# A change to a kernel

A Trainium2 kernel in Tile. Each change is traced through the code before it is run; then its result is given, and at the end why.

## The inputs

From the reference program:

~~~python
D_MODEL = 1024
BATCH = 1
SEQ = 512
DEPTH = 2
DEC_BATCH = 8
DEC_SEQ = 16
PAST_LEN = 512
CHUNK = 64
N_META = 16
Q_BLOCK = 128
EPS = 1e-6
N_AB = (DEPTH + 1) // 2
N_CD = DEPTH // 2
MIX_WIDTH = D_MODEL
S5_WIDTH = D_MODEL // 2
S5_GROUP = 16
G_A = S5_WIDTH // S5_GROUP
P_A = 64
DH_B = 64
H_B = D_MODEL // 256
DV_B = 2 * DH_B
DIFF_QK = H_B * 2 * DH_B
DIFF_V = H_B * DV_B
DH_C = 64
H_C = D_MODEL // 128
FOX_W = H_C * DH_C
FOX_BIAS = 3.0
H_D = D_MODEL // 128
NOPE_D = 64
ROPE_D = 32
V_D = 64
Q_LORA = 3 * D_MODEL // 8
KV_LORA = D_MODEL // 4
ROPE_THETA = 10000.0
D_FF = 256 * ((8 * D_MODEL // 3 + 255) // 256)
AB_IN = S5_WIDTH + 2 * DIFF_QK + DIFF_V
AB_SPLITS = (S5_WIDTH, S5_WIDTH + DIFF_QK, S5_WIDTH + 2 * DIFF_QK)
CD_IN = 3 * FOX_W + H_C + Q_LORA + KV_LORA + ROPE_D
CD_SPLITS = (FOX_W, 2 * FOX_W, 3 * FOX_W, 3 * FOX_W + H_C, 3 * FOX_W + H_C + Q_LORA, 3 * FOX_W + H_C + Q_LORA + KV_LORA)
kernel_name = 'hybrid_streaming_encoder_step'
~~~

The reference program's inputs, by name, type and shape:

~~~text
x_prompt: float32 [1, 512, 1024]
x_sample: float32 [8, 16, 1024]
state_s5_re: float32 [1, 8, 32, 64]
state_s5_im: float32 [1, 8, 32, 64]
cache_diff_k: float32 [1, 8, 512, 4, 128]
cache_diff_v: float32 [1, 8, 512, 4, 128]
cache_fox_k: float32 [1, 8, 512, 8, 64]
cache_fox_v: float32 [1, 8, 512, 8, 64]
cache_fox_logf: float32 [1, 8, 512, 8]
cache_mla_ckv: float32 [1, 8, 512, 256]
cache_mla_kpe: float32 [1, 8, 512, 32]
meta_tokens: float32 [16, 1024]
ffn_norm: float32 [2, 2, 1024]
ffn_w_in: float32 [2, 2, 1024, 5632]
ffn_w_out: float32 [2, 2, 2816, 1024]
mix_norm: float32 [2, 1024]
ab_w_in: float32 [1, 1024, 2048]
ab_w_out: float32 [1, 1024, 1024]
s5_a_re: float32 [1, 32, 64]
s5_a_im: float32 [1, 32, 64]
s5_log_step: float32 [1, 32]
s5_b_re: float32 [1, 32, 64, 16]
s5_b_im: float32 [1, 32, 64, 16]
s5_c_re: float32 [1, 32, 16, 64]
s5_c_im: float32 [1, 32, 16, 64]
s5_d: float32 [1, 512]
s5_glu_w: float32 [1, 512, 512]
s5_glu_b: float32 [1, 512]
diff_q_norm: float32 [1, 64]
diff_k_norm: float32 [1, 64]
diff_lam: float32 [1, 4, 64]
diff_sub_norm: float32 [1, 128]
cd_w_in: float32 [1, 1024, 2216]
cd_w_out: float32 [1, 1024, 1024]
fox_q_norm: float32 [1, 64]
fox_k_norm: float32 [1, 64]
fox_f_bias: float32 [1, 8]
mla_q_a_norm: float32 [1, 384]
mla_q_b: float32 [1, 384, 768]
mla_kv_a_norm: float32 [1, 256]
mla_kv_b: float32 [1, 256, 1024]
mla_q_norm: float32 [1, 96]
mla_k_norm: float32 [1, 96]
~~~

## The kernel

This version passes the check below. Parts that the changes do not touch are left out, as marked.

~~~python
import math
from contextlib import ExitStack
from itertools import chain, islice
import numpy as np
import concourse.bass as bass
import concourse.tile as tile
from concourse import mybir
F = mybir.dt.float32
R = mybir.dt.float32r
I32 = mybir.dt.int32
AF = mybir.ActivationFunctionType
OP = mybir.AluOpType
# ... lines 13 to 15 left out
T = 656
# ... lines 17 to 39 left out
PC = _layout(("gain", 48), ("are", 16), ("aim", 16), ("ls", 16), ("d", 16), ("glub", 4), ("sub", 1),
# ... lines 41 to 86 left out
def prepare(i):
# ... lines 88 to 95 left out
    o["xT"] = x.T.reshape(8, 128, T).transpose(1, 0, 2)
# ... lines 97 to 134 left out
    put("gain", g.reshape(6, 8, 128).transpose(2, 0, 1))
# ... lines 136 to 139 left out
    put("d", np.tile(i["s5_d"][0].reshape(16, 32).T, (4, 1)))
    put("glub", i["s5_glu_b"][0].reshape(4, 128).T)
# ... lines 142 to 164 left out
OUTS = {
    "yT": (128, 8, T), "s5": (128, 2, 16, 9), "dk": (T, 512), "dv": (T, 512), "fk": (T, 512), "fv": (T, 512),
    "lf": (T, 8), "ckv": (T, 256), "kpe": (T, 32),
# ... lines 168 to 210 left out
def wait(n):
    for _ in range(n):
        yield
def run(g):
    for _ in g:
        pass
class Kern:
# ... lines 218 to 247 left out
    def split(self, hi, lo, src, scale=None):
        nc = self.nc
        if scale is None:
            nc.scalar.copy(hi, src)
            nc.vector.tensor_tensor(lo, src, hi.bitcast(F), op=OP.subtract)
        else:
            nc.scalar.activation(hi, src, AF.Copy, scale=scale)
            nc.vector.scalar_tensor_tensor(lo, src, scale, hi.bitcast(F), op0=OP.mult, op1=OP.subtract)
# ... lines 256 to 285 left out
    def wload3(self, ap, n, pool=None, tag="w"):
# ... lines 287 to 292 left out
        self.split(hi[:p, :n], lo[:p, :n], raw)
# ... lines 294 to 303 left out
    def open_h(self, gi):
        self.gain = self.p["gain"][:, gi * 8:gi * 8 + 8]
        self.h = [self.hp.tile([128, 8, T], R, name="h" + x, tag="h" + x) for x in "hl"]
        self.ss = self.hp.tile([128, T], F, name="ss", tag="ss")
    def chunk(self, k, place):
        self.square(k, place)
        self.split(self.h[0][:, k], self.h[1][:, k], self.x[:, k], scale=self.gain[:, k:k + 1])
    def spare(self, k):
        return self.tp.tile([128, T], F, name="sq", tag=("us", "gs")[k % 2])
    def square(self, k, place):
        nc = self.nc
        nc.scalar.activation(place if k else self.ss, self.x[:, k], AF.Square)
        if k:
            nc.vector.tensor_tensor(self.ss, self.ss, place, op=OP.add)
    def first_tokens(self):
        self.hm = self.hp.tile([128, 8, 32], F, name="hm")
        self.nc.vector.tensor_tensor(self.hm, self.x[:, :, 0:32],
                                     self.gain[:, :, None].to_broadcast([128, 8, 32]), op=OP.mult)
    def stats(self, rows=True):
# ... lines 323 to 333 left out
        rt = self.hp.tile([128, 6], F, name="rt", tag="rt", bufs=2)
# ... lines 335 to 338 left out
        rs = (self.htp or self.hp).tile([128, T], F, name="rs", tag="rs")
        for t0, t1, c0, c1 in ((0, 4, 0, 400), (4, 6, 400, 656)):
# ... lines 341 to 345 left out
            nc.scalar.copy(rs[:, c0:c1], p[:, :c1 - c0])
        self.rs = rs
# ... lines 348 to 365 left out
    def open_sums(self):
        self.ns = 0
        places = []
        if self.rk:
            for _ in range(2):
                t = self.rk.tile([128, 2048], R, name="hrow", tag="row")
                places += [t[:, T * i:T * i + T] for i in range(3)]
        n = 12 - len(places)
        t = self.htp.tile([128, n, T], R, name="ht", tag="ht")
        places += [t[:, i] for i in range(n)]
        self.hT = [[(p[:, :HB], p[:, HB:]) for p in places[4 * i:4 * i + 4]] for i in range(3)]
        self.t4 = [self.gp.tile([128, T], F, name="t4" + x, tag="g" + x) for x in "hl"]
# ... lines 378 to 381 left out
    def ffn_sum(self, j):
# ... lines 383 to 385 left out
        ge, go = self.gain[:, 2 * j:2 * j + 1], self.gain[:, 2 * j + 1:2 * j + 2]
        a, b = slice(0, HB), slice(HB, T)
        t1 = self.tp.tile([128, HB], F, name="t1", tag="p1", bufs=1)
        v.tensor_tensor(t1, xe[:, b], xe[:, a], op=OP.subtract)
        self.split(*self.hT[0][j], t1, scale=ge)
        e2 = self.tp.tile([128, HB], F, name="e2", tag="u2", bufs=1)
        nc.scalar.activation(e2, xe[:, b], AF.Copy, scale=ge)
        t3 = self.tp.tile([128, T], F, name="t3", tag="gs")[:, :HB]
        v.scalar_tensor_tensor(t3, xo[:, b], go, e2, op0=OP.mult, op1=OP.subtract)
        t2 = self.tp.tile([128, T], F, name="t2", tag="us")[:, :HB]
        v.scalar_tensor_tensor(t2, xe[:, a], ge, t3, op0=OP.mult, op1=OP.add)
        self.split(*self.hT[1][j], t2)
        self.split(*self.hT[2][j], t3)
        t4 = self.t4[j // 2][:, HB * (j % 2):HB * (j % 2) + HB]
        v.scalar_tensor_tensor(t4, xo[:, a], go, t2, op0=OP.mult, op1=OP.subtract)
    def ffn_sums4(self):
        for j in range(4):
            self.split(self.h[0][:, 2 * j, HB:], self.h[1][:, 2 * j, HB:], self.t4[j // 2][:, HB * (j % 2):HB * (j % 2) + HB])
    def ffn(self, li, gi, last=False, beside=iter(()), w0=None, groups=(5, 5, 4, 4, 4), plain=2, ready=False, then=None):
# ... lines 405 to 407 left out
        if not ready:
            self.open_h(gi)
            for k in range(8):
                self.split(self.h[0][:, k], self.h[1][:, k], self.x[:, k], scale=self.gain[:, k:k + 1])
# ... lines 412 to 414 left out
        A, B = slice(0, HB), slice(HB, T)
# ... lines 416 to 419 left out
        tile = lambda tag: self.tp.tile([128, T], F, name=tag, tag=tag)
# ... lines 421 to 429 left out
        def simple(f):
            ps = []
            for i in range(2):
                w = w0[i] if w0 and not f else self.wload(wi[li, f, :, 1024 * i:1024 * i + 1024], 1024)
# ... lines 434 to 436 left out
                if f == 0 and i == 1 - ready:
                    if not ready:
                        for c in range(8):
                            self.square(c, self.spare(c))
# ... lines 441 to 444 left out
            for p, t in zip(ps, (gs, us)):
                for b, c in enumerate((A, B)):
                    v.tensor_tensor(t[:, c], p[b][:, A], self.rs[:, c], op=OP.mult)
# ... lines 448 to 450 left out
        def put(us):
            G.append([self.gp.tile([128, T], R, name="g" + x, tag="g" + x) for x in "hl"])
            self.split(*G[-1], us)
        def prep_x(f):
# ... lines 455 to 463 left out
            self.split(x[0][:, q0], x[1][:, q0], g[:, q0])
            self.split(x[0][:, q1], x[1][:, q1], u[:, q0])
            w["A11"], w["S1"] = [[t[:, q] for t in x] for q in (q0, q1)]
        def prep_y(f):
# ... lines 468 to 471 left out
            self.split(x[0][:, :1024], x[1][:, :1024], g[:, :1024])
            w["S2"], w["A12"] = [[t[:, q] for t in x] for q in (q0, q1)]
        def prep_z(f):
# ... lines 475 to 477 left out
            w["S3"] = [self.wx.tile([128, 512], R, name="wz" + x, tag="wz" + x) for x in "hl"]
            self.split(*w["S3"], w["z"])
        def prep_v(f):
            w = W[f]
            x = [self.wx.tile([128, 1024], R, name="wv" + x, tag="wv" + x) for x in "hl"]
            self.split(*x, w["u"])
            w["S4"], w["A22"] = [[t[:, q] for t in x] for q in (q0, q1)]
        def head(f, nxt):
            w, s = W[f], S.setdefault(f, {})
            o = S.get(f - 1)
            rs = self.rs
            prep_z(f)
            a = s["a"] = self.bank("a")
            product(w["A11"], block(0, A), a)
            p1 = self.tp.tile([128, HB], F, name="p1", tag="p1", bufs=1)
            nc.scalar.copy(p1, a[:, A])
            c = s["c"] = self.bank("c")
            product(w["S1"], T1, c)
            p5 = self.tp.tile([128, HB], F, name="p5", tag="p5", bufs=1)
            nc.scalar.copy(p5, c[:, A])
            if o:
                tail(f - 1)
            if nxt:
                prep_x(f + 1)
            product(w["S2"], T2, a, start=False)
            u2 = s["u2"] = self.tp.tile([128, HB], F, name="u2", tag="u2", bufs=1)
            nc.scalar.copy(u2, a[:, A])
            prep_v(f)
            d = self.bank("d")
            product(w["A12"], block(1, A), d)
            gs = s["gs"] = tile("gs")
            v.tensor_tensor(gs[:, A], d[:, A], p1, op=OP.add)
            if o:
                v.tensor_tensor(o["us"], o["us"], o["gs"], op=OP.mult)
                put(o["us"])
            if nxt:
                prep_y(f + 1)
            product(w["S3"], T3, a, start=False)
            us = s["us"] = tile("us")
            v.tensor_tensor(us[:, B], a[:, A], p5, op=OP.add)
            v.tensor_tensor(us[:, B], us[:, B], rs[:, B], op=OP.mult)
        def tail(f):
            w, s = W.pop(f), S[f]
            rs = self.rs
            product(w["A22"], T4, s["a"], start=False)
            v.tensor_tensor(s["us"][:, A], s["a"][:, A], rs[:, A], op=OP.mult)
            product(w["S4"], block(1, B), s["c"], start=False)
            gs = s["gs"]
            v.tensor_tensor(gs[:, B], s["c"][:, A], s["u2"], op=OP.add)
            v.tensor_tensor(gs, gs, rs, op=OP.mult)
            nc.scalar.activation(gs, gs, AF.Silu)
        def wout(f0, gs, f=None):
            n = len(gs)
            for o in range(8):
                w = self.wload(wo[li, :, o, f0 * 128:(f0 + n) * 128], n * 128)
                p = [self.bank("dw"[o % 2]) for _ in range(2)]
                for k in range(n):
                    self.unit_k(w, gs[k], k, p, k == 0, k == n - 1)
                for b, c in enumerate((A, B)):
                    v.scalar_tensor_tensor(self.x[:, o, c], p[b][:, A], 0.5, self.x[:, o, c], op0=OP.mult, op1=OP.add)
                if then and f0 + n == 22:
                    then(o)
                if last and f0 + n == 22:
                    nc.sync.dma_start(self.io["o_yT"][:, o], self.x[:, o])
            if f:
                prep_x(f)
                prep_y(f)
        for f in range(plain):
            simple(f)
            self.ffn_sums(4 * (f + 1) // plain)
        self.ffn_sums4()
        prep_x(plain)
        prep_y(plain)
        ends = [sum(groups[:i + 1]) for i in range(len(groups))]
        f0 = 0
        for f in range(plain, 22):
            out = f in ends
            head(f, f < 21 and not out)
            next(beside, None)
            if out:
                wout(f0, G[:f - f0], f + 1 if f < 21 else None)
                del G[:f - f0]
                f0 = f
        tail(21)
        v.tensor_tensor(S[21]["us"], S[21]["us"], S[21]["gs"], op=OP.mult)
        put(S[21]["us"])
        wout(f0, G)
    def project(self, src, width, ps, first=False):
        h = self.h
        quarters = width == 512
        ps += self.accs()
        for kp in range(4):
            hi, lo, raw = self.wload3(src[kp], 2 * width)
            for kk in range(2):
                k = 2 * kp + kk
                c = slice(kk * width, kk * width + width)
                if quarters:
                    for j in range(4):
                        w = slice(kk * width + 128 * j, kk * width + 128 * j + 128)
                        self.nc.tensor.matmul(ps[0][32 * j:32 * j + 32, :128], self.hm[:, k], raw[:, w], start=k == 0,
                                              stop=k == 7)
                for t, (s, n) in list(enumerate(TILES))[quarters:]:
                    self.mm3(ps[t][:n, :width], (h[0][:, k, s:s + n], h[1][:, k, s:s + n]),
                             (hi[:, c], lo[:, c]), k == 0, k == 7)
                if k == 5 and first:
                    self.stats(False)
                yield
    def evacuate(self, ps, width):
        return list(self.evacuated(ps, width))
    def evacuated(self, ps, width):
        for t, (s, n) in enumerate(TILES):
            a = self.av.tile([128, 512], F, name="a", tag="a")
            a, p, r = (a[:, :128], ps[t][:, :128], self.rt[:, 0:1]) if t == 0 and width == 512 else (
                a[:n, :width], ps[t][:n, :width], self.rt[:n, t:t + 1])
            if t % 2 and self.share:
                self.nc.vector.tensor_scalar(a, p, r, None, op0=OP.mult)
            else:
                self.nc.scalar.activation(a, p, AF.Copy, scale=r)
            yield a
    def put_rows(self, out, t, a):
        s, n = TILES[t]
        if t:
            self.nc.sync.dma_start(out[s:s + n], a)
            return
        for j in range(4):
            self.nc.sync.dma_start(out[0:16, 128 * j:128 * j + 128], a[32 * j:32 * j + 16])
    def project_qk(self, src, gain, out, put):
        nc = self.nc
        ps = []
        def finish():
            a = self.evacuate(ps, 512)
            yield
            st = self.sm.tile([128, 6, 8], F, name="qk_st", tag="qk_st", bufs=2)
            nc.vector.memset(st[:, 0], 1.0)
            groups = lambda x: x.rearrange("p (g d) -> p g d", d=64)
            for t in range(6):
                n, w = a[t].shape
                sq = self.ap.tile([128, 512], F, name="qk_sq", tag="sq", bufs=1)[:n, :w]
                nc.scalar.activation(sq, a[t], AF.Square)
                nc.vector.tensor_reduce(st[:n, t, 0:w // 64], groups(sq), op=OP.add, axis=AX.X)
            v = self.sm.tile([128, 48], F, name="qk_v", tag="qk_v", bufs=1)
            nc.vector.tensor_scalar(v, st.rearrange("p a b -> p (a b)"), 1.0 / 64, EPS, op0=OP.mult, op1=OP.add)
            r = self.sm.tile([128, 6, 8], F, name="qk_r", tag="qk_r", bufs=2)
            self.rsqrt(r.rearrange("p a b -> p (a b)"), v, [128, 48])
            for t in range(6):
                n, w = a[t].shape
                av, g = groups(a[t]), w // 64
                nc.vector.tensor_tensor(av, av, r[:n, t, 0:g, None].to_broadcast([n, g, 64]), op=OP.mult)
                if gain is not None:
                    nc.gpsimd.tensor_tensor(av, av, gain[:n, None, :].to_broadcast([n, g, 64]), op=OP.mult)
                    self.put_rows(out, t, a[t])
            for t, (s, n) in enumerate(TILES):
                yield
                b = self.btile()
                bv = b.rearrange("p (c k) -> p c k", c=4)
                if t:
                    for c in range(4):
                        nc.tensor.transpose(bv[:, c, :n], a[t][:n, c * 128:c * 128 + 128], self.ident[:n, :n])
                else:
                    nc.tensor.transpose(b[:, :128], a[0], self.ident)
                    bv = b[:, :128].rearrange("p (c k) -> p c k", c=4)
                put(t, s, n, bv[:, :, :n])
            yield
        return self.project(src, 512, ps), 8, finish()
    def put_k(self, t, s, n, b):
        nc = self.nc
# ... lines 644 to 652 left out
    def put_q(self, scale):
        nc = self.nc
        def put(t, s, n, b):
            for hf in range(2):
                r, o = slice(64 * hf, 64 * hf + 64), slice(64 - 64 * hf, 128 - 64 * hf)
                if t in (0, 5):
# ... lines 659 to 661 left out
                    nc.scalar.activation(out, i, AF.Copy, scale=scale[r])
                else:
                    hi, lo = (self.qS[x, :, hf, s - 16:s - 16 + n] for x in (r, o))
                    nc.scalar.activation(hi, b[r], AF.Copy, scale=scale[r])
                    nc.vector.scalar_tensor_tensor(lo, b[r], scale[r], hi.bitcast(F), op0=OP.mult, op1=OP.subtract)
# ... lines 667 to 677 left out
    def put_v(self, out):
        yield from wait(3)
# ... lines 680 to 704 left out
    def s5_prep(self, pool):
# ... lines 706 to 717 left out
        nc.scalar.activation(self.s5_r4, lre, AF.Exp, scale=4.0)
# ... lines 719 to 755 left out
        self.split(th, self.s5_tl, t2)
        self.s5_th = th.bitcast(F)
    def s5_tables(self, pool, e):
# ... lines 759 to 788 left out
        nc.scalar.activation(f0, self.ca["slot"], AF.Copy, scale=self.s5_th[:, th])
# ... lines 790 to 795 left out
        for n, x in (("cos", f2), ("sin", f0)):
            c = sub(n)
            nc.scalar.activation(c[:, 0:133], x, AF.Sin, scale=2.0 * PI_LIM)
# ... lines 799 to 872 left out
    def s5_glu(self, pool, G, out):
# ... lines 874 to 877 left out
        for jh, j2 in halves:
            gh.append([pool.tile([128, 4, hb], R, name=f"glu_{jh}{i}") for i in "hl"])
            for c in range(4):
                raw = pool.tile([128, 2, NS], F, name="glu_g", tag="glu_g", bufs=2)
                nc.sync.dma_start(raw, G[c, :, j2])
                self.split(gh[jh][0][:, c], gh[jh][1][:, c], raw.rearrange("p j s -> p (j s)"))
            yield
        c5 = lambda t: t[:, :, 133:].rearrange("p j (s k) -> p j s k", k=5)[:, :, :, 0:4]
        for o in range(4):
            w = self.wload(self.io["gluw"][o], 512)
            mo = pool.tile([128, T], F, name="glu_o", tag="glu_o", bufs=2)
# ... lines 889 to 903 left out
    def s5_u(self, us):
# ... lines 905 to 907 left out
        for c in range(4):
# ... lines 909 to 918 left out
            rs = self.rs
            per = lambda a: a.rearrange("p (b i) -> p i b", i=4)
            for d, b, s0, s1, r0 in ((slice(0, 82), 0, 0, 328, 0), (slice(82, 132), 1, 0, 200, 328)):
                nc.vector.tensor_tensor(u[:, :, d], per(p[:, b, s0:s1]), per(rs[:, r0:r0 + s1 - s0]), op=OP.mult)
            nc.vector.tensor_tensor(u[:, :, 133:].rearrange("p i (s k) -> p i s k", k=5)[:, :, :, 0:4],
                                    p[:, 1, 200:328].rearrange("p (s k i) -> p i s k", k=4, i=4),
                                    rs[:, NP:].rearrange("p (s k i) -> p i s k", k=4, i=4), op=OP.mult)
# ... lines 926 to 928 left out
    def kload(self, ap, new):
# ... lines 930 to 933 left out
        self.split(v(hi)[:, :, :512], v(lo)[:, :, :512], raw[:, :1024].rearrange("p (c k) -> p c k", c=2))
# ... lines 935 to 937 left out
    def exp_rows(self, S, mn, f=None):
# ... lines 939 to 942 left out
        nc.scalar.activation(S, S, AF.Exp, bias=mn, scale=-1.0, accum_out=l)
# ... lines 944 to 973 left out
    def row_values(self, at, b, S, V, vn, right, scale, done):
# ... lines 975 to 1000 left out
        if scale is None:
            nc.scalar.copy(Os, O)
        else:
            nc.scalar.activation(Os, O, AF.Copy, scale=scale)
# ... lines 1005 to 1083 left out
    def diff_prompt(self, h, at, lamneg, gain):
# ... lines 1085 to 1111 left out
        def values():
            yield from self.prompt_pv(at, [P], st["v"], self.mo[:, 4 + h, 16:528])
            yield
            yield from self.sub_norm(at, gain, (h,), (1, 2, 3, 4))
            yield
        return scores(), values()
    def sub_norm(self, at, gain, heads, tiles):
# ... lines 1119 to 1123 left out
        for i, h in enumerate(heads):
            sq = at.tile([128, 512], F, name="sn_sq", tag="sn_sq", bufs=1)[:, :s1 - s0]
            nc.scalar.activation(sq, self.mo[:, 4 + h, s0:s1], AF.Square)
            for j, t in enumerate(tiles):
                s, n = TILES[t]
                c = i * nt + j
                nc.tensor.matmul(p[:n, c:c + 1], sq[:, s - s0:s - s0 + n], self.ones, start=c == 0, stop=c == w - 1,
# ... lines 1131 to 1136 left out
        yield from wait(3)
        for i, h in enumerate(heads):
# ... lines 1139 to 1145 left out
            nc.vector.scalar_tensor_tensor(m, m, gain, p, op0=OP.mult, op1=OP.mult)
    def out_take(self, c):
        self.split(self.mh[0][:, c], self.mh[1][:, c], self.mo[:, c])
        self.nc.sync.dma_start(self.mo[:, c], self.dram["X"][:, c])
    def out_project(self, src, stages, between):
# ... lines 1151 to 1162 left out
        for chunks, g, n in stages:
            run(weave((products(chunks), 2 * len(chunks)), (g, n)))
        self.x = self.mo
        between()
        for o in range(8):
# ... lines 1168 to 1174 left out
            self.chunk(o, self.qb.rearrange("p c a b -> p (c a b)")[:, :T])
    def out_start(self, pool):
        self.mh = [pool.tile([128, 8, T], R, name="mo_" + x) for x in "hl"]
    def spill(self, c):
        self.nc.sync.dma_start(self.dram["X"][:, c], self.x[:, c])
# ... lines 1180 to 1272 left out
    def mla_qa(self, gains):
        nc = self.nc
        ps = []
        def finish():
# ... lines 1277 to 1280 left out
            for t, (s, n) in enumerate(TILES):
                sq = self.ap.tile([128, 512], F, name="qa_sq", tag="sq", bufs=1)
                nc.scalar.activation(sq[:n, :384], a[t][:n], AF.Square, accum_out=st[:n, t:t + 1])
# ... lines 1284 to 1288 left out
            for t, (s, n) in enumerate(TILES):
# ... lines 1290 to 1293 left out
                self.split(self.qaf[0][:, :, s:s + n], self.qaf[1][:, :, s:s + n], b[:, 0:3, :n])
            yield
        return self.project(self.io["cdqa"], 384, ps, True), 8, finish()
    def mla_down(self, gains):
# ... lines 1298 to 1300 left out
        def finish():
# ... lines 1302 to 1308 left out
            for t, (s, n) in enumerate(TILES):
                nc.vector.tensor_tensor(z[:n, t], a[t][:n, 288:296], gains["fb"][:n], op=OP.add)
                sq = self.ap.tile([128, 512], F, name="kv_sq", tag="sq", bufs=1)
                nc.scalar.activation(sq[:n, :256], a[t][:n, :256], AF.Square, accum_out=st[:n, t:t + 1])
# ... lines 1313 to 1331 left out
            for out in (self.dram["LF"], self.io["o_lf"]):
                nc.sync.dma_start(out[0:16], l[:16, 0])
                nc.sync.dma_start(out[16:T].rearrange("(t p) h -> p t h", p=128), l[:, 1:6])
            sq = self.ap.tile([128, 512], F, name="kp_sq", tag="sq", bufs=1)
            nc.vector.memset(self.kp2, 1.0)
            for t, (s, n) in enumerate(TILES):
                nc.scalar.activation(sq[:n, :32], kp[:n, t], AF.Square, accum_out=self.kp2[:n, t:t + 1])
            for t, (s, n) in enumerate(TILES):
# ... lines 1340 to 1343 left out
                self.split(self.ckT[0][:, :, s:s + n], self.ckT[1][:, :, s:s + n], b[:, 0:2, :n])
            nc.sync.dma_start(self.dram["CN"], a[5][:, :256])
            for i in range(2):
                nc.gpsimd.tensor_copy(self.ckn[i], self.ckT[i][:, :, NP:T])
            ext = self.ap.tile([128, 512], F, name="kp_x", tag="sq", bufs=1)
# ... lines 1349 to 1353 left out
            self.split(self.kp5[0][64:96], self.kp5[1][64:96], b[64:96, :128])
            yield
        return self.project(self.io["cdr"], 296, ps), 8, finish()
    def stage(self, dst, src, scale=None):
# ... lines 1358 to 1360 left out
        if scale is None:
            nc.scalar.copy(t, src)
        else:
            nc.scalar.activation(t, src, AF.Copy, scale=scale)
        nc.sync.dma_start(dst, t)
    def mla_q(self, half, gq):
# ... lines 1367 to 1377 left out
        def finish():
# ... lines 1379 to 1383 left out
            for t, (s, n) in enumerate(TILES):
# ... lines 1385 to 1387 left out
                sq = self.ap.tile([128, 512], F, name="mq_sq", tag="sq", bufs=1)[:n, :384]
                nc.scalar.activation(sq, a[t], AF.Square)
                nc.vector.tensor_reduce(self.stq[:n, t, 4 * half:4 * half + 4], sq.rearrange("p (g d) -> p g d", g=4),
# ... lines 1391 to 1398 left out
    def mla_kv(self):
# ... lines 1400 to 1415 left out
        def finish():
            st = self.sm.tile([128, 6, 8], F, name="kv_s8", tag="kv_st", bufs=1)
            nc.vector.memset(st, 1.0)
            for t, (s, n) in enumerate(TILES):
                sq = self.ap.tile([128, 512], F, name="kv_sq", tag="sq", bufs=1)
                nc.scalar.activation(sq[:n], a[t][:n], AF.Square)
                nc.vector.tensor_reduce(st[:n, t], sq[:n].rearrange("p (g d) -> p g d", g=8), op=OP.add, axis=AX.X)
# ... lines 1423 to 1443 left out
    def load_wk(self, pool):
        raw = self.raw(self.io["wk"].rearrange("p l n -> p (l n)"), 1024)
        self.wk = [pool.tile([128, 2, 512], R, name="wk" + x) for x in "hl"]
        self.split(self.wk[0], self.wk[1], raw[:, :1024].rearrange("p (l n) -> p l n", l=2))
    def mla_absorb(self):
        nc = self.nc
        q = [x[:96, :1024].rearrange("p (h t) -> p h t", h=8)
             for x in self.wload(self.dram["Q"][:, :, NP:T].rearrange("h d t -> d h t"), 1024)]
        w4 = lambda half: self.wload(self.io["wkT"][:, 4 * half:4 * half + 4].rearrange("p h n -> p (h n)"), 1024)
        nxt = w4(0)
        yield from wait(3)
        for h in range(0, 8, 2):
# ... lines 1456 to 1463 left out
            for l in range(2):
                bv = b[:, 256 * l:256 * l + 256].rearrange("p (h b q) -> p b h q", h=2, b=8)
                self.split(self.qlat[0][:, l, :, h:h + 2], self.qlat[1][:, l, :, h:h + 2], bv)
# ... lines 1467 to 1477 left out
    def exp_scaled(self, S, src, mx, r):
# ... lines 1479 to 1482 left out
        nc.scalar.activation(S, src, AF.Exp, bias=nm, scale=r, accum_out=l)
        return l
    def mla_prompt(self, pair, at, get_pool):
# ... lines 1486 to 1489 left out
        def scores():
# ... lines 1491 to 1496 left out
            yield from wait(3)
# ... lines 1498 to 1513 left out
    def mla_meta(self, at):
        nc = self.nc
        qk = []
        for nm in "QK":
# ... lines 1518 to 1520 left out
            self.split(x[0], x[1], raw)
# ... lines 1522 to 1525 left out
        self.split(v[0], v[1], vr)
        yield from wait(3)
# ... lines 1528 to 1542 left out
        yield from wait(2)
# ... lines 1544 to 1547 left out
        self.split(PT[0], PT[1], pt[:16, :128])
# ... lines 1549 to 1564 left out
    def past_norms(self, pool):
# ... lines 1566 to 1568 left out
        for b in range(8):
# ... lines 1570 to 1572 left out
            for kc in range(4):
# ... lines 1574 to 1577 left out
                sq = pool.tile([128, 8, 64], F, name="ksq", tag="ksq", bufs=1)
                nc.scalar.activation(sq, p.rearrange("p (h d) -> p h d", h=8), AF.Square)
                nc.vector.tensor_reduce(st[:, kc], sq, op=OP.add, axis=AX.X)
# ... lines 1581 to 1583 left out
    def mla_rows(self, b, at, olT, vpool):
# ... lines 1585 to 1594 left out
        def rest():
# ... lines 1596 to 1609 left out
            self.split(kp[0][64:96, :512], kp[1][64:96, :512], kraw[64:96])
# ... lines 1611 to 1630 left out
            vn = vpool.tile([16, 256], F, name="vn", tag="vn", bufs=2)
            nc.sync.dma_start(vn, self.dram["CN"][16 * b:16 * b + 16])
            PT = at.tile([128, 5, 128], F, name="rPT", tag="rPT", bufs=2)
            pt = self.btile().rearrange("p (k r) -> p k r", k=4)
            x = self.btile()
            for kc in range(4):
                nc.tensor.transpose(pt[:, kc], S[:, kc * 128:kc * 128 + 128], self.ident)
            nc.tensor.transpose(x[:16, 256:384], S[:, 512:528], self.ident)
            nc.vector.tensor_copy(PT[:, 0:4], pt)
            nc.scalar.copy(PT[:16, 4], x[:16, 256:384])
            yield
            O = self.btile()[:, :256]
            for kc in range(4):
                nc.tensor.matmul(O, PT[:, kc], V[:, kc], start=kc == 0, stop=False)
            nc.tensor.matmul(O, PT[:16, 4], vn, start=False, stop=True)
            Os = at.tile([128, 256], F, name="Os", tag="Os", bufs=2)
            nc.scalar.activation(Os, O, AF.Copy, scale=rl)
            yield
            f = self.btile()
            for l in range(2):
                nc.tensor.transpose(f[:, l * 128:l * 128 + 128], Os[:, l * 128:l * 128 + 128], self.ident)
            fv = f[:, :256].rearrange("p (l h q) -> p l h q", l=2, h=8)
            w = slice(16 * b, 16 * b + 16)
            for l in range(2):
                self.split(olT[0][:, l, :, w], olT[1][:, l, :, w], fv[:, l])
            yield
        return keys(), rest()
    def mla_values(self, olT):
        nc = self.nc
        vh, vl = self.wload(self.io["wv"].rearrange("p l n -> p (l n)"), 1024)
        for c in range(4):
            p = self.btile()
            for l in range(2):
                w = slice(512 * l + 128 * c, 512 * l + 128 * c + 128)
                self.mm3(p[:, :256], (vh[:, w], vl[:, w]),
                         [o[:, l, 2 * c:2 * c + 2].rearrange("p h t -> p (h t)") for o in olT], l == 0, l == 1)
            for hf in range(2):
                r = slice(64 * hf, 64 * hf + 64)
                nc.vector.tensor_copy(self.mo[r, 4 + c, NP:T], p[r, 128 * hf:128 * hf + 128])
def build(tc, io, stage=99, dbg=None):
    k = Kern(tc, io, dbg)
    nc = tc.nc
    es = ExitStack()
    L, Rr = "left", "right"
    cp = es.enter_context(tc.tile_pool(name="c", bufs=1))
    k.sm = es.enter_context(tc.tile_pool(name="sm", bufs=2))
    k.wp = es.enter_context(tc.tile_pool(name="w", bufs=2))
    k.psum(3, 2)
    k.p = k.const(cp, PC, "pc")
    k.c = k.const(cp, C0, "c0")
    k.ident = k.c["ident"]
    k.ones = cp.tile([128, 1], F, name="ones")
    k.kr = cp.tile([128, 256], F, name="kr")
    nc.vector.memset(k.ones, 1.0)
    dr = es.enter_context(tc.tile_pool(name="dr", bufs=1, space=DRAM))
    k.dram = {"X": dr.tile([128, 8, T], F, name="X"), "U": dr.tile([4, 128, 4, NS], F, name="U"),
              "G": dr.tile([4, 128, 4, NS], F, name="G"), "LF": dr.tile([T, 8], F, name="LF"),
              "M": dr.tile([128, 4, T], F, name="M"), "S": dr.tile([16, 128, SCAN["_n"]], F, name="S"), "FC": dr.tile([72, 16, 528], F, name="FC"),
              "Q": dr.tile([8, 96, T], F, name="Q"), "K": dr.tile([8, 96, NP], F, name="K"),
              "V": dr.tile([NP, 512], F, name="V"), "VN": dr.tile([T, 512], F, name="VN"),
              "CN": dr.tile([128, 256], F, name="CN")}
    k.hp, close_h = k.pool("h0", L)
    k.htp, close_ht = k.pool("ht0", L)
    k.gp, close_g = k.pool("g0", L, bufs=5)
    k.tp, close_t = k.pool("t0", L, bufs=1)
    k.wx, close_wx = k.pool("wx0", L)
    k.psum_ffn()
    cap, close_ca = k.pool("ca", Rr)
    xp, close_x = k.pool("x0", Rr)
    k.x = xp.tile([128, 8, T], F, name="x")
    w0 = []
    for c in range(8):
        nc.sync.dma_start(k.x[:, c], io["xT"][:, c])
        if c in (0, 7):
            w0.append(k.wload(io["wi"][0, 0, :, 1024 * len(w0):1024 * len(w0) + 1024], 1024))
    k.ca = k.const(cap, CA, "ca", queue=nc.sync)
    ra = k.const(cap, RA, "ra", rows=True, queue=nc.sync)
    tp, close_tab = k.pool("tab", Rr)
    def tables():
        k.s5_prep(cap)
        yield
        for e in range(16):
            yield from k.s5_tables(tp, e)
    def then(c):
        if c == 0:
# ... lines 1716 to 1722 stand in the diff
    close_g()
    close_ht()
    k.htp = None
    k.psum(3, 2)
    if stage == 1:
        nc.sync.dma_start(io["o_yT"], k.x)
        close_h(); close_x(); close_ca(); k.ps_close(); es.close()
        return
    lv = ra["lam"].rearrange("p (a d) -> p a d", a=4)
    lt = cap.tile([128, 2, 64], F, name="lt")
    nc.vector.tensor_tensor(lt, lv[:, 0::2], lv[:, 1::2], op=OP.mult)
    ls = cap.tile([128, 2], F, name="lsum")
    nc.vector.tensor_reduce(ls, lt, op=OP.add, axis=AX.X)
    nc.scalar.activation(ls, ls, AF.Exp)
    lam_init = 0.8 - 0.6 * math.exp(-0.3 * 0)
    lamneg = cap.tile([128, 1], F, name="lamneg")
    nc.vector.tensor_tensor(lamneg, ls[:, 1:2], ls[:, 0:1], op=OP.subtract)
    nc.vector.tensor_scalar(lamneg, lamneg, -lam_init, None, op0=OP.add)
    lamc = cap.tile([128, 1], F, name="lamc")
    nc.vector.tensor_scalar(lamc, lamneg, -1.0, None, op0=OP.add)
    nc.vector.tensor_scalar(lamc, lamc, k.ca["msel"], 1.0, op0=OP.mult, op1=OP.add)
    subg = cap.tile([128, 1], F, name="subg")
    nc.vector.tensor_scalar(subg, k.p["sub"], 1.0 - lam_init, None, op0=OP.mult)
    k.s5o = cap.tile([128, 2, 16, 9], F, name="s5o")
    k.first_tokens()
    close_x()
    k.ap, close_a = k.pool("a0", L, bufs=7)
    k.av = k.ap
    qkp, close_qk = k.pool("qk0", Rr)
    two = lambda pool, shape, name: [pool.tile(shape, R, name=name + i) for i in "hl"]
    k.qk_tiles(qkp, qkp)
    k.ca.update(k.const(qkp, CB, "cb"))
    sp, close_s = k.pool("s5", Rr)
    def ahead(pool):
        yield from wait(6)
        k.load_wk(pool)
        yield from wait(4)
        k.past_squares(pool)
        yield from wait(4)
        k.ahead["dkT", 0] = k.row_load("dkT", 0)
        yield
    def s5():
        for e in range(8):
            while k.nu <= e // 2:
                yield
            yield from k.s5_scan(sp, e, k.dram["U"], k.dram["G"])
        close_s()
        nc.sync.dma_start(io["o_s5"], k.s5o)
        k.np, k.close_np = k.pool("np", Rr)
        k.rk, k.close_rk = k.pool("rk0", Rr)
        gp, close_gl = k.pool("glu", Rr)
        yield from wait(6)
        yield from weave((k.s5_glu(gp, k.dram["G"], k.dram["M"]), 20), (ahead(k.np), 16))
        close_gl()
        yield
    qg = cap.tile([128, 1], F, name="qg")
    nc.vector.tensor_scalar(qg, k.p["dq"], -0.125, None, op0=OP.mult)
    projections = jobs([k.project_qk(io["abqkv"][1], ra["dk"], io["o_dk"], k.put_k),
                        k.project_qk(io["abqkv"][0], None, None, k.put_q(qg)),
                        k.project_v(io["abqkv"][2])], 8)
    run(weave((chain(k.s5_u(k.ap), projections), 50), (s5(), 50)))
    close_a()
    close_h()
    mop, close_mo = k.pool("mo0", L)
    k.mo = mop.tile([128, 8, T], F, name="mo")
    k.psum(2, 4)
    at, close_at = k.pool("at0", L, bufs=3)
    norms = k.past_norms(k.np)
    next(norms)
    rp, close_rp = k.pool("rp0", Rr, bufs=2)
    for b in range(2):
        k.ahead["dv", b] = k.row_load("dv", b, rp)
    rows = chain(wait(8), stagger(chain(*k.diff_rows(b, at, rp, lamc)) for b in range(9)))
    heads, tail = all_but_last((k.diff_prompt(h, at, lamneg, subg) for h in range(4)), 9, 13)
    run(weave((rows, 54), (heads, 77), (chain(wait(4), norms), 36)))
    nc.sync.dma_start(k.mo[:, 0:4], k.dram["M"])
    close_rp()
    k.close_rk()
    sp, close_s = k.pool("ms0", Rr)
    k.out_start(sp)
    late = [k.sub_norm(at, subg, (0, 1, 2, 3), (t,)) for t in (0, 5)]
    if stage == 2:
        run(weave(*((g, 4) for g in late), (tail, 13)))
        nc.sync.dma_start(io["o_yT"], k.mo)
        close_at(); close_mo(); close_s(); k.close_np(); close_qk(); close_ca(); k.ps_close(); es.close()
        return
    next(tail)
    late = weave((islice(tail, 7), 7), *((g, 4) for g in late))
    def between():
        close_at()
        k.hp, k.close_h = k.pool("h1", L)
        k.open_h(1)
    k.out_project(io["abo"], [((0, 1), late, 15), ((2, 3, 4, 5, 6), tail, 5), ((7,), iter(()), 1)], between)
    close_s()
    k.close_np()
    close_qk()
    close_ca()
    cdp, close_cd = k.pool("cd", Rr)
    k.cd = k.const(cdp, CD, "cd")
    rd = k.const(cdp, RD, "rd", rows=True)
    k.rk, close_rk = k.pool("rk1", Rr, bufs=2)
    k.gp, close_g = k.pool("g1", L, bufs=6)
    k.htp, close_ht = k.pool("ht1", L)
    k.wx, close_wx = k.pool("wx1", L)
    k.tp, close_t = k.pool("t1", L, bufs=2)
    k.psum_ffn()
    def then(c):
        if c == 0:
            k.open_h(2)
        k.chunk(c, k.spare(c))
    k.ffn(1, 1, beside=k.put_v(io["o_dv"]), ready=True, then=then)
    k.ffn(2, 2, ready=True, then=k.spill)
# ... lines 1835 to 1850 left out
    k.hp, close_h = k.pool("h2", Rr)
    k.open_h(5)
    for c in range(8):
        k.chunk(c, k.hp.tile([128, T], F, name="sq", tag="sq"))
# ... lines 1855 to 1877 left out
    k.qaf = [flat[:, 2048 * i:2048 * i + 3 * T].rearrange("p (c t) -> p c t", c=3) for i in range(2)]
    k.ckT = two(qap, [128, 2, T], "ckT")
# ... lines 1880 to 1886 left out
    run(jobs([k.mla_qa(rd), k.mla_down(rd), (keys, n, chain(finish, k.forget_sums())), k.mla_kv(),
# ... lines 1888 to 1895 left out
    k.mo = mop.tile([128, 8, T], F, name="mo")
# ... lines 1897 to 1900 left out
    def rows():
        rp, close_rp = k.pool("rp1", Rr, bufs=2)
        yield from wait(8)
        yield from stagger(chain(*k.fox_rows(b, at, rp)) for b in range(9))
# ... lines 1905 to 1914 left out
        yield from stagger(chain(*k.mla_rows(b, at, olT, pool)) for b in range(8))
# ... lines 1916 to 1922 left out
    items = chain((k.fox_prompt(c, at) for c in range(4)), (k.mla_prompt(p, at, pair_pool) for p in range(4)))
    pairs, tail = all_but_last(items, 11, 8)
    run(weave((rows(), 110), (pairs, 127)))
# ... lines 1926 to 1928 left out
    if stage in (4, 5):
        run(tail)
# ... lines 1931 to 1934 left out
    def between():
        close_at()
        k.hp, k.close_h = k.pool("h3", Rr)
        k.open_h(3)
# ... lines 1939 to 1948 left out
    k.ffn(3, 3, last=True, beside=k.put_v(io["o_fv"]), ready=True)
# ... lines 1950 to 1973 left out
def finish(r):
    y = r["yT"].transpose(1, 0, 2).reshape(1024, T).T
# ... lines 1976 to 1984 left out
~~~

## The check

Each version is built for the chip and then run in the instruction-level simulator with its race detector on. The run must end, and the outputs must be finite and agree with the reference within bounds. A version can fail by a data race, a semaphore race, a deadlock, NaN or inf, wrong values, a read of memory that it has not written, or a refusal by the build. The simulator fills memory that was never written with NaN and refuses most reads of bytes that still belong to an earlier tile. Tile gives a tile its slot at its first write; tiles of one tag take their slots in the order in which the code first writes them, while other ready work may be reordered; a deadlock over slots is found when the kernel is built.

## Change 1, to the kernel above

~~~diff
--- before.py
+++ after.py
@@ -1716,7 +1716,7 @@
             k.open_h(4)
         k.chunk(c, k.spare(c))
         k.spill(c)
-    k.ffn(0, 0, beside=chain(wait(2), tables()), w0=w0, groups=(4, 4, 4, 4, 3, 3), then=then)
+    k.ffn(0, 0, beside=chain(wait(3), tables()), w0=w0, groups=(4, 4, 4, 4, 3, 3), plain=3, then=then)
     close_tab()
     close_wx()
     close_t()
~~~

### Trace

1. The diff has one hunk with one altered line, the call `k.ffn(0, 0, ...)`.
 - `wait(2)` becomes `wait(3)` in the `beside` chain.
 - `plain=3` replaces the default `plain=2`.
 - Touched: the number of `simple(f)` trips, the `ffn_sums` arguments, the first `head` index, the slots of tags `gh`/`gl`/`gs`/`us`, and how many times `beside` is resumed.

2. Do the sums still get built? `self.ffn_sums(4 * (f + 1) // plain)` gives 2, 4 before. It gives 4//3=1, 8//3=2, 12//3=4 after. The final argument is 4 either way, so if it is a running target all four `ffn_sum(j)` are traced (the body is left out). `ffn_sum` reads `self.x` and `self.gain`, and `x` is first altered in `wout`, later than all three trips. The coverage closes.

3. Does `ffn_sums4` overwrite `h` too early? It writes `self.h[0][:, 2 * j, HB:]`, bytes that belong to the plain operand. It is called once, after the loop over `range(plain)`, so the third `simple` is traced first and Tile orders its reads before that write. This closes.

4. Do the `g` slots hold? Pool `g0` has `bufs=5`. First writes in tag `gh` run: put 0, `t4h` (in `ffn_sum(0)`), put 1, put 2, then put 3 in `head(4)`. That is five tiles in five slots. Put 4 comes in `head(5)`, after `wout` at f=4 has read `G[:4]` and after `ffn_sums4` has read `t4`. Tag `gl` is no fuller: `t4l` is first written at j=2, after put 2. No slot cycle appears.

5. Do the groups line up? `groups=(4, 4, 4, 4, 3, 3)` gives `ends` 4, 8, 12, 16, 19, 22. `prep_x(3)` and `prep_y(3)` precede `head(3)`, where `S.get(2)` is None, so no tail is traced. `head(4)` finds `S[3]`, traces `tail(3)` and puts index 3; then `out` is true and `G[:4]` has four entries. At f=21, `head(21, False)` puts 20, and after the loop `tail(21)` and a put of 21 leave `G` with 19, 20, 21. The group bookkeeping closes. Tags `gs` and `us` with one slot are refilled in code order by `simple` and `ffn_sum`.

6. Is `beside` still run to its end? The only resumption is `next(beside, None)`, one per trip of `for f in range(plain, 22)`. That is 20 resumptions before and 19 after. The printed end of `ffn` (`tail(21)`, `put`, `wout`) does not drain the generator, and the caller moves straight to `close_tab()`.

7. Count what the chain needs. `tables()` runs `k.s5_prep(cap)`, yields, then does `yield from k.s5_tables(tp, e)` for 16 values of e. Before: two waits at f=2, 3, the prep at f=4, leaving 17 resumptions, f=5..21, for 16 tables. After: three waits at f=3, 4, 5, the prep at f=6, leaving 15 resumptions, f=7..21.

8. How many yields has one `s5_tables`? Its body is left out. The earlier version passes with 17 resumptions after the prep, so 16 tables fit in them, which matches one yield per table. At one yield each, f=7 begins e=0, f=14 begins e=7 and f=21 begins e=14. Table e=15 is never traced. A yield at the head of each body would lose e=14 as well. Only markedly fewer yields, such as none per table, would leave all 16 traced.

9. Who needs table 15? `k.dram["S"]` is a DRAM tile `[16, 128, SCAN["_n"]]`, sixteen slices matching the sixteen e values. Later `s5()` runs `k.s5_scan(sp, e, ...)` for e in 0..7; its body is left out, but two slices per trip use all sixteen. With e=15 untraced, no instruction writes slice 15. The simulator's fill there is NaN. The scan loads the slices of `k.dram["S"]`, and its results go to `k.s5o` and to `G`, hence to `o_s5` and `yT`.

10. Weighing: slots, groups, sums and overwrite order hold. The fault is a generator cut short by two resumptions, certain on every schedule if each table yields once. Missing tables should first show as NaN reached through the scan; an outright refusal of the unwritten read is the nearer alternative, wrong finite values the further. The remaining doubt is the unprinted yield count.

Verdict before the run: it produces NaN or inf (chance of passing: 10 in 100).

### Result

The version produced NaN or inf.

~~~text
NonfiniteError: S_84 has 252416 nan elements, 100%
~~~

## Trying a fix

Steps 6 to 9 found this fault. The 252416 elements of S_84 are 128 rows of 1972, likely unwritten slices of k.dram["S"], all NaN. With 19 resumptions, wait(1) leaves the tables the 17 they had; wait(2) would leave 16, enough only if nothing of a table follows its yield.

~~~diff
--- before.py
+++ after.py
@@ -1717,5 +1717,5 @@
         k.chunk(c, k.spare(c))
         k.spill(c)
-    k.ffn(0, 0, beside=chain(wait(3), tables()), w0=w0, groups=(4, 4, 4, 4, 3, 3), plain=3, then=then)
+    k.ffn(0, 0, beside=chain(wait(1), tables()), w0=w0, groups=(4, 4, 4, 4, 3, 3), plain=3, then=then)
     close_tab()
     close_wx()
~~~

The wait takes f=3, the prep falls at f=4 and the tables get f=5 to f=21, the same trips as in the passing version, so all sixteen slices should be written before close_tab(). plain=3 stays. What remains is a second fault the NaN hid, such as an error in the third plain block or in the left-out parts of simple and ffn_sums. The build already accepted the slots, so this weighs little. Chance of passing: 90 in 100.

The patched version passed the check.

The run confirms that 17 resumptions after the prep are enough beside `plain=3`; the patched version was not run on a chip. It cures the fault, for the tables are traced again at the trips they had. It gives up the change's longer wait, not the third plain block. `run(beside)` before `tail(21)` is another place. The reading of the slice and the yields rested on left-out lines.

## Why change 1 failed

The rule is the check's: memory that no instruction has written is NaN. A generator's instructions enter the program only when it is resumed, and `ffn` resumes `beside` only through `next(beside, None)`. Before the change the same undrained call was safe because its 17 resumptions were enough.

A chip would be harmed, by the code: no instruction computes the missing table, and the scan would use whatever the DRAM held. Not run.

The trace in hindsight. The forecast was right. Steps 6 to 8 decided it, and steps 6 and 7 hold on a recount.

Step 8 rested on the left-out body of `s5_tables`; step 9 on that of `s5_scan`, for "two slices per trip use all sixteen". The two runs show that 15 resumptions after the prep are too few and that 17 suffice. They do not show whether 16 would do, nor whether e=14 was lost too, since neither the slice width nor the slice that S_84 holds is printed. Step 9's path on to `o_s5` and `yT` was not observed. Step 10's doubt about a refusal is settled: the unwritten bytes came up as NaN. The patched version also bears out steps 2 to 5: the sums, slots and groups pass with `plain=3`.

To carry over. When a change alters the trip count of a loop that advances a side generator once per trip, count the resumptions left against the yields the generator needs, and look for a drain after the loop.
